# A change to a kernel

A Trainium2 kernel in raw Bass. Each change is traced through the code before it is run; then its result is given, and at the end why.

## The inputs

From the reference program:

~~~python
D_MODEL = 1024
BATCH = 1
SEQ = 256
DEPTH = 2
DEC_BATCH = 1
DEC_SEQ = 256
PAST_LEN = 128
N_EVEN = (DEPTH + 1) // 2
N_ODD = DEPTH // 2
ALPHA = (2.0 * DEPTH) ** 0.25
BETA = (8.0 * DEPTH) ** -0.25
LN_EPS = 1e-5
D_FF = 2816
CONV_W = 4
CONV_PAD_LEFT = 2
ML_WIDTH = D_MODEL
ML_HEADS = 4
ML_DH = ML_WIDTH // ML_HEADS
ML_QKV_BLOCK = 4
ML_NBLK = ML_WIDTH // ML_QKV_BLOCK
ML_CHUNK = 128
LRU_WIDTH = D_MODEL
LRU_BLOCKS = 16
LRU_BDIM = LRU_WIDTH // LRU_BLOCKS
LRU_C = 8.0
HG_HEADS = 8
HG_DH = 128
HG_WIDTH = HG_HEADS * HG_DH
HG_CHUNK = 16
RET_HEADS = 4
RET_DK = 256
RET_DV = 256
RET_QK_WIDTH = RET_HEADS * RET_DK
RET_WIDTH = RET_HEADS * RET_DV
RET_CHUNK = 128
ROPE_BASE = 10000.0
EVEN_SIZES = [ML_WIDTH, ML_WIDTH, LRU_WIDTH, LRU_WIDTH]
ODD_SIZES = [HG_WIDTH] * 5 + [RET_QK_WIDTH, RET_QK_WIDTH, RET_WIDTH, RET_WIDTH]
EVEN_IN = sum(EVEN_SIZES)
ODD_IN = sum(ODD_SIZES)
kernel_name = 'hybrid_bidir_mlstm_rglru_hgrn2_retnet_encoder'
~~~

The reference program's inputs, by name, type and shape:

~~~text
x_prompt: float32 [1, 256, 1024]
x_sample: float32 [1, 256, 1024]
ffn_a_w_in: float32 [2, 1024, 5632]
ffn_a_w_out: float32 [2, 2816, 1024]
ffn_b_w_in: float32 [2, 1024, 5632]
ffn_b_w_out: float32 [2, 2816, 1024]
ln_g: float32 [2, 3, 1024]
ln_b: float32 [2, 3, 1024]
ev_w_in: float32 [1, 1024, 4096]
ev_w_out: float32 [1, 2048, 1024]
ml_conv_w: float32 [1, 4, 1024]
ml_conv_b: float32 [1, 1024]
ml_wq: float32 [1, 256, 4, 4]
ml_wk: float32 [1, 256, 4, 4]
ml_wv: float32 [1, 256, 4, 4]
ml_w_ig: float32 [1, 2, 3072, 4]
ml_b_ig: float32 [1, 2, 4]
ml_w_fg: float32 [1, 2, 3072, 4]
ml_b_fg: float32 [1, 2, 4]
ml_norm_g: float32 [1, 1024]
lru_conv_w: float32 [1, 4, 1024]
lru_conv_b: float32 [1, 1024]
lru_w_a: float32 [1, 2, 16, 64, 64]
lru_b_a: float32 [1, 2, 1024]
lru_w_x: float32 [1, 2, 16, 64, 64]
lru_b_x: float32 [1, 2, 1024]
lru_lambda: float32 [1, 2, 1024]
od_w_in: float32 [1, 1024, 9216]
od_w_out: float32 [1, 2048, 1024]
hg_lb_logits: float32 [2, 1024]
hg_norm_g: float32 [1, 1024]
ret_norm_g: float32 [1, 1024]
~~~

## The kernel

This version passes the check below. Parts that the changes do not touch are left out, as marked.

~~~python
from contextlib import ExitStack
import concourse.bass as bass
import numpy as np
from concourse import mybir
F32 = mybir.dt.float32
F32R = mybir.dt.float32r
U8 = mybir.dt.uint8
ALU = mybir.AluOpType
ACT = mybir.ActivationFunctionType
P = 128
SEQS, L = 2, 256
T = SEQS * L
SB = L // P
NB = SEQS * SB
D = 1024
KD = D // P
FF = 2816
FT = FF // P
KH = FT // 2
DEPTH = 2
ALPHA = (2.0 * DEPTH) ** 0.25
EPS = 1e-5
IN_SLOTS, OUT_SLOTS = 2 * FT, 2 * KD
EV_SLOTS, OD_SLOTS = 4 * KD, 9 * KD
NH = 4
HT = 2
HG = 8
LEVELS = 7
BY_ACT = (0, 1, 3, 4, 6, 7)
LOW_DVE = (0, 3, 6)
POOL_SUBS = 2
PAD = 3
AHEAD = (1, 3, 4, 6)
VEC = {}
for _name, _n in (("ln_g", 6 * KD), ("ln_b", 6 * KD), ("ml_cw", 4 * KD), ("ml_cb", KD), ("ml_g", KD),
                  ("lru_cw", 4 * KD), ("lru_cb", KD), ("b_a", 2 * KD), ("b_x", 2 * KD), ("lam", 2 * KD),
                  ("lb", 2 * KD), ("hg_g", KD), ("ret_g", KD)):
    VEC[_name] = sum(n for _, n in VEC.values()), _n
NV = sum(n for _, n in VEC.values())
CON = {}
# ... lines 41 to 43 left out
NC = sum(n for _, n in CON.values())
NO = 2 * L + NH * 3 * P
def build(nc, a):
    off = [(nc.sbuf_base + 63) // 64 * 64]
    def at(name, shape, dt, where):
        return nc.alloc_sbuf_tensor_at(name, shape, dt, offset=where)
    def size(shape, dt):
        n = 1
        for s in shape[1:]:
            n *= s
        return (n * (1 if dt == U8 else 4) + 31) // 32 * 32
    def sb(name, shape, dt=F32, area=off):
        t = at("sb_" + name, shape, dt, area[0])
        area[0] += size(shape, dt)
        assert area[0] <= nc.sbuf_usable_end, (name, area[0], nc.sbuf_usable_end)
        return t
    x = sb("x", [P, KD, T])
    xh = sb("xh", [P, KD, T], F32R)
    xl = sb("xl", [P, KD, T], F32R)
    raw = sb("raw", [P, 2, KH * P])
    wh = sb("wh", [P, 2, KH * P], F32R)
    wl = sb("wl", [P, 2, KH * P], F32R)
    con = sb("con", [P, NC])
    vec = sb("vec", [P, NV])
    pmask = sb("pmask", [P, LEVELS, P], U8)
    w4 = sb("w4", [P, 3, KD, 4])
    wg = sb("wg", [P, 3 * KD, 4, NH])
    gb = sb("gb", [NH, 4])
    sel = sb("sel", [NH, NH, P])
    sp = sb("sp", [P, 3, 2 * KD])
    hbias = sb("hbias", [P, 4 * KD])
    lb = sb("lb", [P, 3, KD])
    gT = sb("gT", [P, 2, NB, NH])
    odd_area = [off[0]]
    odc = sb("odc", [P, NO], F32, odd_area)
    ev_area = [off[0]]
    negM = sb("negM", [NH, 2, T], F32, ev_area)
    thr = sb("thr", [NH, 2, T], F32, ev_area)
    free = max(odd_area[0], ev_area[0])
    fa = [free]
    hh = sb("hh", [P, FT, T], F32R, fa)
    hl = sb("hl", [P, FT, T], F32R, fa)
    sg = sb("sg", [P, 2, T], F32, fa)
    hf = sb("hf", [P, 2, T], F32, fa)
    lt = at("sb_lt", [P, 4, T], F32, fa[0] - 4 * T * 4)
# ... lines 89 to 136 left out
    TA = sb("TA", [P, 3, T], F32, ha)
    TB = sb("TB", [P, 3, T // 2], F32, ha)
    Lo = sb("Lo", [P, 2, T], F32, ha)
    Up = sb("Up", [P, 2, T], F32, ha)
    KQ = sb("KQ", [P, 2, 2, T], F32, hy)
# ... lines 142 to 158 left out
    rrec = sb("rrec", [P, T], F32, ra)
    def cn(name):
        o, n = CON[name]
        return con[:, o:o + n]
    def vc(name, i, n=1):
        return vec[:, bass.ds(VEC[name][0] + i, n)]
    ident, tri = cn("ident"), cn("tri")
    cos, sin = odc[:, 0:L], odc[:, L:2 * L]
    def seqs(ap):
        return ap.rearrange("p (s t) -> p s t", s=SEQS)
    def blocks(ap):
        return ap.rearrange("p (b t) -> p b t", b=NB)
    def halves(ap, B):
        v = ap.rearrange("p r (n two b) -> p r n two b", two=2, b=B)
        return v[:, :, :, 0, :], v[:, :, :, 1, :]
    def spread(ap, B):
        return ap[:, :, :, None].to_broadcast([P, 2, T // (2 * B), B])
    with ExitStack() as ctx:
        ps = ctx.enter_context(nc.psum_tensor("ps", [P, 8, T], F32))
        def sem(name):
            return ctx.enter_context(nc.semaphore("s_" + name))
        const_in, odd_in, out_done = sem("const_in"), sem("odd_in"), sem("out_done")
        x_in = [sem(f"x_in{k}") for k in range(KD)]
        raw_in, bd_in = [sem("raw_in0"), sem("raw_in1")], [sem("bd_in0"), sem("bd_in1")]
        hi_done, lo_done, w_used = sem("hi_done"), sem("lo_done"), sem("w_used")
        prep_d, prep_a = sem("prep_d"), sem("prep_a")
        step_done = sem("step_done")
        y_done, mean_mm, sum_done, sq_done = sem("y_done"), sem("mean_mm"), sem("sum_done"), sem("sq_done")
        var_mm, var_in, rstd_done = sem("var_mm"), sem("var_in"), sem("rstd_done")
        msq_done, m_done, sub_done = sem("msq_done"), sem("m_done"), sem("sub_done")
        x_dve, x_act, xh_done, xl_pool, xl_dve = (sem(n) for n in ("x_dve", "x_act", "xh_done", "xl_pool", "xl_dve"))
        scaled = sem("scaled")
        silu_done, glu_done, h_done = sem("silu_done"), sem("glu_done"), sem("h_done")
        um_zero, u_ev, c_lin, c_done, bd_done = sem("um_zero"), sem("u_ev"), sem("c_lin"), sem("c_done"), sem("bd_done")
        q_mm, k_mm, v_mm, q_ev, k_ev, v_ev = (sem(n) for n in ("q_mm", "k_mm", "v_mm", "q_ev", "k_ev", "v_ev"))
        vt_mm, vt_ev, gates_mm, gtok_ev, rows_mm = (sem(n) for n in ("vt_mm", "vt_ev", "gates_mm", "gtok_ev", "rows_mm"))
# ... lines 195 to 218 left out
        stages = []
# ... lines 220 to 222 left out
        MIX_EVEN, MIX_ODD = NH + KD, HG + NH
        class Slot:
            def __init__(self, n0, i, per, j):
                self.half, self.par = n0 // 2 + (per // 2) * i + j // 2, j % 2
                self.n = 2 * self.half + self.par
        block = ctx.enter_context(nc.Block())
        @block.sync
        def _(sync):
            def load(src, kt, sl):
                sync.wait_ge(hi_done, sl.n + 1)
                sync.wait_ge(lo_done, sl.n + 1)
                sync.dma_start(raw[:, sl.par, 0:kt * P], src).then_inc(raw_in[sl.par], 16)
            def stream(w, first, n, kt, n0, begun=False):
                if begun:
                    load(slot_of(w, first + 1), kt, Slot(n0, 0, 2, 1))
                with sync.Fori(int(begun), n // 2) as i:
                    for j in range(2):
                        load(slot_of(w, first + 2 * i + j), kt, Slot(n0, i, 2, j))
            def slot_of(w, n):
                return w[bass.ds(n, 1), :, :].rearrange("a p c -> (a p) c")
# ... lines 243 to 269 left out
            for k in range(KD):
                by_act = sum(m <= k for m in BY_ACT)
                if k in BY_ACT:
                    sync.wait_ge(x_act, len(BY_ACT) * (len(stages) - 1) + by_act)
                else:
                    sync.wait_ge(x_dve, (KD - len(BY_ACT)) * (len(stages) - 1) + k + 1 - by_act)
                sync.dma_start(a["out"][k, :, :], x[:, k, :]).then_inc(out_done, 16)
            sync.wait_ge(out_done, 16 * KD)
        @block.gpsimd
        def _(pool):
            pool.sem_inc(lo_done, 2)
            for t, name in ((con, "con"), (vec, "vec"), (mask_f, "pmask"), (w4, "w4"), (wg, "wg"), (gb, "gb"), (sel, "sel")):
                pool.dma_start(t[:], a[name]).then_inc(const_in, 16)
            def lo(kt, sl):
                pool.wait_ge(hi_done, sl.n + 3)
                n = kt * P
                pool.tensor_tensor(wl[:, sl.par, 0:n], raw[:, sl.par, 0:n], wh[:, sl.par, 0:n].bitcast(F32),
                                   ALU.subtract).then_inc(lo_done, 1)
            def los(n, kt, n0, last, begun=False):
                if begun:
                    lo(kt, Slot(n0, 0, 2, 2))
                with pool.Fori(int(begun), n // 2 - 1) as i:
                    for j in range(1, 3):
                        lo(kt, Slot(n0, i, 2, j))
                lo(kt, Slot(n0, n // 2 - 1, 2, 1))
                if last:
                    lo(last, Slot(n0, n // 2 - 1, 2, 2))
            def low_of_x(n):
                for k in range(KD):
                    if k not in LOW_DVE:
                        pool.wait_ge(xh_done, KD * n + k + 1)
                        pool.tensor_tensor(xl[:, k, :], x[:, k, :], xh[:, k, :].bitcast(F32),
                                           ALU.subtract).then_inc(xl_pool, 1)
            lo(KD, Slot(0, 0, 2, 0))
            low_of_x(0)
            lo(KD, Slot(0, 0, 2, 1))
            for st, (kind, n0, fi) in enumerate(stages):
# ... lines 307 to 311 left out
                    los(2 * KD, KD, n0, KD, begun=True)
                    los(2 * KD, KD, n0 + 2 * KD, KD)
                    los(OUT_SLOTS, KD, n0 + EV_SLOTS, KD if more else 0)
                else:
                    los(OD_SLOTS, KD, n0, KD, begun=True)
                    los(OUT_SLOTS, KD, n0 + OD_SLOTS, KD if more else 0)
                pool.wait_ge(m_done, st + 1)
                pool.wait_ge(sq_done, (KD - 1) * (st + 1))
                for k in range(KD - POOL_SUBS, KD):
                    pool.tensor_tensor(x[:, k, :], x[:, k, :], lt[:, 0, :], ALU.subtract).then_inc(sub_done, 1)
                if more:
                    lo(KD, Slot(stages[st + 1][1], 0, 2, 1))
                    low_of_x(st + 1)
        @block.tensor
        def _(pe):
            pe.sem_inc(w_used, 2)
            for s in (lg_mm, rvt_mm, a_pv, a_diag_mm):
                pe.sem_inc(s, 1)
            def proj(bank, kt, sl, rh, rl, start=True, stop=True):
                pe.wait_ge(hi_done, sl.n + 3)
                pe.wait_ge(lo_done, sl.n + 3)
                out = ps[:, bank, :]
                for k in range(kt):
                    w_h, w_l = (w[:, sl.par, k * P:k * P + P] for w in (wh, wl))
                    pe.matmul(out, w_l, rh(k), start=start and k == 0, stop=False)
                    pe.matmul(out, w_h, rl(k), start=False, stop=False)
                    mm = pe.matmul(out, w_h, rh(k), start=False, stop=stop and k == kt - 1)
                mm.then_inc(w_used, 1)
            def of_x(bank, sl, fresh=None):
                def x_l(k):
                    return xl[:, k, :]
                def x_h(k):
                    if fresh is not None:
                        s, n = (xl_dve, LOW_DVE) if k in LOW_DVE else (xl_pool, tuple(set(range(KD)) - set(LOW_DVE)))
                        pe.wait_ge(s, len(n) * fresh + sum(m <= k for m in n))
                    return xh[:, k, :]
                proj(bank, KD, sl, x_h, x_l)
            def ffn_in(fi, n0, st):
                with pe.Fori(0, FT // 2) as i:
                    for b in range(2):
                        pe.wait_ge(glu_done, FT * fi + 2 * i + b + 1)
                        of_x(2 * b, Slot(n0, i, 4, 2 * b), st if b == 0 else None)
                        of_x(2 * b + 1, Slot(n0, i, 4, 2 * b + 1))
            def out_phase(ln, n0, kt, parts, second_half):
                def tiles(i, first=False):
                    for b in range(2):
                        pe.wait_ge(y_done, KD * ln + 2 * i + b + 1)
                        for kh, (rh, rl) in enumerate(parts):
                            if first and b == 0 and kh == 1:
                                pe.wait_ge(*second_half)
                            proj(4 + b, kt, Slot(n0, i, 4, 2 * b + kh), rh, rl, start=kh == 0, stop=kh == 1)
                tiles(0, first=True)
                for k in range(2):
                    pe.wait_ge(y_done, KD * ln + k + 3)
                    mm = pe.matmul(ps[:, 6, :], cn("mean_256"), x[:, k, :], start=k == 0, stop=k == 1)
                mm.then_inc(mean_mm, 1)
                with pe.Fori(1, KD // 2) as i:
                    tiles(i)
                pe.wait_ge(sum_done, (KD - 1) * (ln + 1))
                pe.matmul(ps[:, 6, :], cn("mean_d"), lt[:, 0, :], start=True, stop=True).then_inc(mean_mm, 1)
                pe.wait_ge(sq_done, (KD - 1) * (ln + 1))
                pe.matmul(ps[:, 7, :], cn("mean_d"), lt[:, 1, :], start=True, stop=True).then_inc(var_mm, 1)
            def head_mean(c, bank, src, banked):
                pe.wait_ge(hv_done, c + 1)
                banked()
                for z in range(HT):
                    mm = pe.matmul(ps[:, bank, :], cn("mean_256"), src[:, z, :], start=z == 0, stop=z == HT - 1)
                mm.then_inc(hmean_mm, 1)
            def head_var(c, bank, src):
                pe.wait_ge(hsq_done, c + 1)
                for z in range(HT):
                    mm = pe.matmul(ps[:, bank, :], cn("mean_256"), src(z), start=z == 0, stop=z == HT - 1)
                mm.then_inc(hvar_mm, 1)
            def even(n0, st):
                for t in range(KD + 2):
                    if t < KD:
# ... lines 388 to 433 left out
                def keys_queries(h):
                    if h >= 1:
                        pe.wait_ge(s_done, 2 * h)
                    for q in range(SEQS):
                        for sb_ in range(SB):
                            for z in range(HT):
                                o = q * L + sb_ * P
                                mm = pe.matmul(ps[:, 6 + q, sb_ * L:(sb_ + 1) * L], k_all[:, HT * h + z, o:o + P],
                                               q_all[:, HT * h + z, q * L:(q + 1) * L],
                                               start=z == 0, stop=z == HT - 1)
                    mm.then_inc(qk_mm, 1)
# ... lines 445 to 492 left out
                def lru(i, j):
                    t = 2 * i + j
                    pe.wait_ge(lu_ev, t + 1)
                    of_x(0, Slot(n1, i, 4, 2 * j))
                    pe.wait_ge(gelu_done, t + 1)
                    of_x(1, Slot(n1, i, 4, 2 * j + 1))
                    pe.wait_ge(lx_done, t + 1)
                    pe.wait_ge(bd_in[j], 32 * (i + 1))
                    for g in range(4):
                        pe.wait_ge(lt_done, 4 * t + 1)
                        pe.matmul(ps[:, 2 + g, :], lbd[:, j, g, :], lx[:].rearrange("p s t -> p (s t)"),
                                  start=True, stop=True).then_inc(lg_mm, 1)
# ... lines 505 to 511 left out
                def front(h):
                    pe.wait_ge(a_i, h + 1)
                    for b_ in range(NB):
                        mm = pe.transpose(ps[:, 3, b_ * P:(b_ + 1) * P], hi_[:, b_ * P:(b_ + 1) * P], ident)
                    mm.then_inc(a_vt_mm, 1)
                def diag(h):
                    pe.wait_ge(a_kq, h + 1)
                    pe.wait_ge(a_off, h + 1)
                    for b_ in range(NB):
                        c = slice(b_ * P, (b_ + 1) * P)
                        mm = pe.matmul(ps[:, 5, c], ks[:, c], hq[:, c], start=True, stop=True)
                    mm.then_inc(a_diag_mm, 1)
# ... lines 524 to 526 left out
                    def nxt(k):
                        pe.wait_ge(*read[k])
                        of_x(hgrn_in[k], Slot(n0, i, 10, 5 * b + 5 + k))
# ... lines 530 to 578 left out
                    def slot(m, bank):
                        of_x(bank, Slot(n1, r, 8, m))
# ... lines 581 to 615 left out
                def turn_v(r, z):
                    pe.wait_ge(rv_ev, HT * r + z + 1)
                    pe.wait_ge(rvt_ev, HT * r + z + 1)
                    for b_ in range(NB):
                        mm = pe.transpose(ps[:, 5, b_ * P:(b_ + 1) * P], rv[:, b_ * P:(b_ + 1) * P], ident)
                    mm.then_inc(rvt_mm, 1)
# ... lines 622 to 647 left out
        def _(act):
            def split(kt, sl):
                act.wait_ge(raw_in[sl.par], 16 * (sl.half + 1))
                act.wait_ge(w_used, sl.n + 1)
                act.activation(wh[:, sl.par, 0:kt * P], raw[:, sl.par, 0:kt * P], ACT.Copy).then_inc(hi_done, 1)
            def ln_and_exp():
                act.preload_act_table_set("natural_log_exp_and_others")
            def used(sl):
                act.wait_ge(w_used, sl.n + 3)
            def ffn(fi, n0, nxt):
                def tile(i, b, after, begun=False):
                    if not begun:
                        split(KD, Slot(n0, i, 4, 2 * b + 1))
                    split(after, Slot(n0, i, 4, 2 * b + 2))
                    used(Slot(n0, i, 4, 2 * b))
                    act.wait_ge(glu_done, FT * fi + 2 * i + b + 1)
                    act.activation(sg[:, b, :], ps[:, 2 * b, :], ACT.Silu).then_inc(silu_done, 1)
# ... lines 665 to 671 left out
                out_splits(n0 + IN_SLOTS, KH, nxt)
            def out_splits(n0, kt, nxt):
                with act.Fori(0, OUT_SLOTS // 2 - 1) as i:
                    split(kt, Slot(n0, i, 2, 1))
                    split(kt, Slot(n0, i, 2, 2))
                split(kt, Slot(n0, OUT_SLOTS // 2 - 1, 2, 1))
                if nxt:
                    split(KD, Slot(n0, OUT_SLOTS // 2 - 1, 2, 2))
            def layer_norm(ln):
                ln_and_exp()
                act.wait_ge(mean_mm, 2 * ln + 2)
                act.activation(lt[:, 0, :], ps[:, 6, :], ACT.Copy).then_inc(m_done, 1)
                act.wait_ge(sq_done, (KD - 1) * (ln + 1))
                act.wait_ge(m_done, ln + 1)
                act.activation(lt[:, 2, :], lt[:, 0, :], ACT.Square).then_inc(msq_done, 1)
                act.wait_ge(var_in, ln + 1)
                act.activation(lt[:, 1, :], lt[:, 3, :], ACT.Ln).then_inc(rstd_done, 1)
                act.wait_ge(rstd_done, 2 * ln + 1)
                act.activation(lt[:, 3, :], lt[:, 1, :], ACT.Exp, scale=-0.5).then_inc(rstd_done, 1)
                if ln < len(stages) - 1:
                    split(KD, Slot(stages[ln + 1][1], 0, 2, 1))
                for k in range(KD):
                    if k in BY_ACT:
                        act.wait_ge(scaled, KD * ln + k + 1)
                        act.activation(x[:, k, :], x[:, k, :], ACT.Identity, scale=vc("ln_g", ln * KD + k),
                                       bias=vc("ln_b", ln * KD + k)).then_inc(x_act, 1)
                    if ln < len(stages) - 1:
                        if k in BY_ACT:
                            act.wait_ge(x_act, len(BY_ACT) * ln + sum(m <= k for m in BY_ACT))
                        else:
                            act.wait_ge(x_dve, (KD - len(BY_ACT)) * ln + sum(m not in BY_ACT for m in range(k + 1)))
                        act.activation(xh[:, k, :], x[:, k, :], ACT.Copy).then_inc(xh_done, 1)
            def head_square(c, src, dst):
                act.wait_ge(hcen_done, c + 1)
                act.activation(dst, src[:], ACT.Square).then_inc(hsq_done, 1)
            def head_rstd(c, r):
                ln_and_exp()
                act.wait_ge(hvar_in, c + 1)
                act.activation(r, r, ACT.Ln).then_inc(hrstd_done, 1)
                act.wait_ge(hrstd_done, 2 * c + 1)
                act.activation(r, r, ACT.Exp, scale=-0.5).then_inc(hrstd_done, 1)
            def even(n0):
                for t in range(KD + 2):
                    if t < KD:
# ... lines 716 to 720 left out
                        if t >= 2:
                            act.wait_ge(c_lin, t - 1)
                            act.wait_ge(v_mm, t - 1)
                        act.activation(um[:, t % 2, :, 2:2 + L], seqs(ps[:, t % 2, :]), ACT.Copy).then_inc(u_ev, 1)
                    if t >= 2:
                        m = t - 2
                        act.wait_ge(vt_mm, m + 1)
                        act.activation(vT[:, :, m * P:(m + 1) * P], blocks(ps[:, 5, :]), ACT.Copy).then_inc(vt_ev, 1)
                    if 1 <= t <= KD:
                        m = t - 1
                        act.wait_ge(q_mm, m + 1)
                        act.activation(q_all[:, m, :], ps[:, 2, :], ACT.Copy).then_inc(q_ev, 1)
                        act.wait_ge(k_mm, m + 1)
                        act.activation(k_all[:, m, :], ps[:, 3, :], ACT.Copy, scale=1.0 / 16.0).then_inc(k_ev, 1)
                        act.wait_ge(v_mm, m + 1)
                        act.activation(vf[:, m % 2, :], ps[:, 4, :], ACT.Copy).then_inc(v_ev, 1)
                    if t < KD:
                        act.wait_ge(c_lin, t + 1)
                        act.activation(seqs(cc[:, t % 2, :]), cv[:], ACT.Silu, bias=vc("ml_cb", t)).then_inc(c_done, 1)
                act.wait_ge(gates_mm, 1)
                act.activation(gtok[:].rearrange("p b y h -> p (b y h)"), ps[:, 6, 0:NB * 4 * NH],
                               ACT.Copy).then_inc(gtok_ev, 1)
                ln_and_exp()
                for d in range(2):
# ... lines 745 to 751 left out
                act.wait_ge(rows_a, 5)
                act.activation(g1[:], g1[:], ACT.Exp, scale=-1.0).then_inc(rows_a, 1)
                act.wait_ge(rows_a, 6)
                act.activation(g2[:], g1[:], ACT.Ln, bias=1.0).then_inc(rows_a, 1)
                act.wait_ge(gT_mm, 1)
                act.activation(gT[:].rearrange("p d b h -> p (d b h)"), ps[:, 4, 0:2 * NB * NH],
                               ACT.Copy).then_inc(gT_ev, 1)
                act.wait_ge(marg_done, 1)
                act.activation(thr[:], g1[:], ACT.Exp).then_inc(thr_done, 1)
                for h in range(NH):
                    for d in range(2):
# ... lines 763 to 791 left out
                def u(i, j):
                    split(KD, Slot(n1, i, 4, 2 * j + 1))
                    used(Slot(n1, i, 4, 2 * j))
                    act.activation(lum[:, :, 2:2 + L], seqs(ps[:, 0, :]), ACT.Copy).then_inc(lu_ev, 1)
# ... lines 796 to 829 left out
                def front(i, b):
                    h = 2 * i + b
                    used(Slot(n0, i, 10, 5 * b))
                    act.wait_ge(a_diag_mm, h + 1)
                    act.activation(hq[:], ps[:, 0, :], ACT.Sigmoid).then_inc(a_sig, 1)
                    for d in range(2):
                        used(Slot(n0, i, 10, 5 * b + 1 + d))
                        act.activation(TA[:, d, :], ps[:, 1 + d, :], ACT.Sigmoid).then_inc(a_sig, 1)
                    used(Slot(n0, i, 10, 5 * b + 4))
                    act.wait_ge(mix_done, MIX_EVEN + h - 1)
                    act.activation(hgs[:, b % 2, :], ps[:, 4, :], ACT.Sigmoid).then_inc(a_sig, 1)
                    act.activation(hi_[:], ps[:, 3, :], ACT.Copy).then_inc(a_i, 1)
                def mix(i, b, more):
                    h = 2 * i + b
                    def ahead(k):
                        split(KD, Slot(n0, i, 10, 5 * b + 5 + k + 1))
# ... lines 846 to 882 left out
                    def sl(m):
                        return Slot(n1, r, 8, m)
# ... lines 885 to 918 left out
            for k in range(KD):
                act.wait_ge(x_in[k], 16)
                act.activation(xh[:, k, :], x[:, k, :], ACT.Copy).then_inc(xh_done, 1)
            split(KD, Slot(0, 0, 2, 1))
            act.wait_ge(const_in, 16 * 7)
            lam = vc("lam", 0, 2 * KD)
            act.activation(sp[:, 1, :], lam, ACT.Abs).then_inc(prep_a, 1)
            act.wait_ge(prep_a, 1)
            act.activation(sp[:, 1, :], sp[:, 1, :], ACT.Exp, scale=-1.0).then_inc(prep_a, 1)
            act.wait_ge(prep_a, 2)
            act.activation(sp[:, 1, :], sp[:, 1, :], ACT.Ln, bias=1.0).then_inc(prep_a, 1)
            act.wait_ge(prep_d, 1)
            act.activation(lb[:, 0:2, :], lb[:, 0:2, :], ACT.Exp).then_inc(prep_a, 1)
            for st, (kind, n0, fi) in enumerate(stages):
                more = st < len(stages) - 1
# ... lines 934 to 943 left out
        def _(dve):
            steps = [0]
            def step(ins, n=None):
                steps[0] += 1
                ins.then_inc(step_done, 1)
                dve.wait_ge(step_done, steps[0] + loop[0])
            loop = [0]
            class passes:
                def __init__(self, var, n, per):
                    self.var, self.n, self.per = var, n, per
                def __enter__(self):
                    loop[0], self.at = self.per * self.var, steps[0]
                def __exit__(self, *_):
                    assert steps[0] - self.at == self.per, (steps[0] - self.at, self.per)
                    steps[0] += self.per * (self.n - 1)
                    loop[0] = 0
            def ffn(fi, n0):
                n_ = FT // 2
                with dve.Fori(0, n_) as i, passes(i, n_, 2):
                    for b in range(2):
                        j = 2 * i + b
                        dve.wait_ge(silu_done, FT * fi + j + 1)
                        dve.wait_ge(w_used, Slot(n0, i, 4, 2 * b + 1).n + 3)
                        dve.scalar_tensor_tensor(hf[:, b, :], sg[:, b, :], 0.5, ps[:, 2 * b + 1, :], ALU.mult,
                                                 ALU.mult).then_inc(glu_done, 1)
# ... lines 969 to 971 left out
                        dve.tensor_tensor(hl[:, bass.ds(j, 1), :].rearrange("p a t -> p (a t)"), hf[:, b, :],
                                          hh_j.bitcast(F32), ALU.subtract).then_inc(h_done, 1)
            def residual(ln, n0):
                S, Q, sq = (lt[:, k, :] for k in range(3))
                c = ps[:, 6, :]
                for k in range(2):
                    dve.wait_ge(w_used, Slot(n0, 0, 4, 2 * k + 1).n + 3)
                    dve.scalar_tensor_tensor(x[:, k, :], x[:, k, :], ALPHA, ps[:, 4 + k, :], ALU.mult,
                                             ALU.add).then_inc(y_done, 1)
                dve.wait_ge(mean_mm, 2 * ln + 1)
                dve.tensor_tensor(x[:, 0, :], x[:, 0, :], c, ALU.subtract)
                step(dve.tensor_tensor(x[:, 1, :], x[:, 1, :], c, ALU.subtract))
                dve.tensor_tensor(S, x[:, 0, :], x[:, 1, :], ALU.add).then_inc(sum_done, 1)
                dve.tensor_tensor(sq, x[:, 0, :], x[:, 0, :], ALU.mult)
                step(dve.tensor_tensor(Q, x[:, 1, :], x[:, 1, :], ALU.mult))
                dve.tensor_tensor(Q, Q, sq, ALU.add).then_inc(sq_done, 1)
                n_ = KD // 2 - 1
                with dve.Fori(0, n_) as i, passes(i, n_, 4):
                    for b in range(2):
                        k = 2 * i + b + 2
                        x_k = x[:, bass.ds(k, 1), :].rearrange("p a t -> p (a t)")
                        step(dve.scalar_tensor_tensor(x_k, x_k, ALPHA, c, ALU.mult, ALU.subtract))
                        dve.wait_ge(w_used, Slot(n0, i, 4, 2 * b + 5).n + 3)
                        dve.tensor_tensor(x_k, x_k, ps[:, 4 + b, :], ALU.add).then_inc(y_done, 1)
                        dve.wait_ge(y_done, KD * ln + k + 3)
                        dve.wait_ge(sum_done, (KD - 1) * ln + k - 1)
                        dve.tensor_tensor(S, S, x_k, ALU.add).then_inc(sum_done, 1)
                        dve.wait_ge(sq_done, (KD - 1) * ln + k - 1)
                        step(dve.tensor_tensor(sq, x_k, x_k, ALU.mult))
                        dve.tensor_tensor(Q, Q, sq, ALU.add).then_inc(sq_done, 1)
            def layer_norm(ln):
                def sub(k):
                    return dve.tensor_tensor(x[:, k, :], x[:, k, :], lt[:, 0, :], ALU.subtract)
                dve.wait_ge(m_done, ln + 1)
                sub(0)
                dve.wait_ge(msq_done, ln + 1)
                dve.wait_ge(var_mm, ln + 1)
                dve.scalar_tensor_tensor(lt[:, 3, :], ps[:, 7, :], EPS, lt[:, 2, :], ALU.add,
                                         ALU.subtract).then_inc(var_in, 1)
                sub(1)
                step(sub(2))
                dve.wait_ge(rstd_done, 2 * ln + 2)
                for k in range(KD):
                    if 3 <= k < KD - POOL_SUBS:
                        step(sub(k))
                    if k >= KD - POOL_SUBS:
                        dve.wait_ge(sub_done, POOL_SUBS * ln + k - (KD - POOL_SUBS) + 1)
                    dve.tensor_tensor(x[:, k, :], x[:, k, :], lt[:, 3, :], ALU.mult).then_inc(scaled, 1)
                    if k not in BY_ACT:
                        dve.wait_ge(scaled, KD * ln + k + 1)
                        dve.tensor_scalar(x[:, k, :], x[:, k, :], vc("ln_g", ln * KD + k), vc("ln_b", ln * KD + k),
                                          ALU.mult, ALU.add).then_inc(x_dve, 1)
                    if k - 2 in LOW_DVE and ln < len(stages) - 1:
                        low_of_x(ln + 1, k - 2)
                if ln < len(stages) - 1:
                    for k in range(KD - 2, KD):
                        if k in LOW_DVE:
                            low_of_x(ln + 1, k)
                dve.wait_ge(scaled, KD * (ln + 1))
            def low_of_x(n, k):
                dve.wait_ge(xh_done, KD * n + k + 1)
                dve.tensor_tensor(xl[:, k, :], x[:, k, :], xh[:, k, :].bitcast(F32), ALU.subtract).then_inc(xl_dve, 1)
            def head_cen(c, bank, v):
                dve.wait_ge(hmean_mm, c + 1)
                dve.tensor_tensor(v[:], v[:], ps[:, bank, None, :].to_broadcast([P, HT, T]),
                                  ALU.subtract).then_inc(hcen_done, 1)
            def head_norm(c, bank, v, r, g, tile, z_, yh, yl):
                dve.wait_ge(hvar_mm, c + 1)
                dve.tensor_scalar(r, ps[:, bank, :], EPS, None, ALU.add).then_inc(hvar_in, 1)
                dve.wait_ge(hrstd_done, 2 * c + 2)
                step(dve.tensor_tensor(v[:], v[:], r[:, None, :].to_broadcast([P, HT, T]), ALU.mult))
# ... lines 1043 to 1048 left out
                dve.tensor_tensor(yl[:, bass.ds(tile, HT), :], v[:], y_h.bitcast(F32),
                                  ALU.subtract).then_inc(mix_done, 1)
            def conv(src, dst, w, b, t):
                for j in range(4):
                    wj = vc(w, KD * j + t)
                    if j:
                        ins = dve.scalar_tensor_tensor(dst[:], src[:, :, j:j + L], wj, dst[:], ALU.mult, ALU.add)
                    elif b:
                        ins = dve.tensor_scalar(dst[:], src[:, :, 0:L], wj, vc(b, t), ALU.mult, ALU.add)
                    else:
                        ins = dve.tensor_scalar(dst[:], src[:, :, 0:L], wj, None, ALU.mult)
                    if j < 3:
                        step(ins)
                return ins
            def even(n0):
                dve.memset(um[:], 0.0).then_inc(um_zero, 1)
                for t in range(KD):
# ... lines 1066 to 1073 left out
                    if t >= 1:
                        dve.wait_ge(c_done, t)
                    conv(um[:, t % 2], cv, "ml_cw", None, t).then_inc(c_lin, 1)
                dve.wait_ge(rows_a, 7)
                dve.memset(one[:], 1.0)
                step(dve.scalar_tensor_tensor(gf[:], gf[:], 0.0, g2[:], ALU.min, ALU.subtract))
                def scan(dst, d0, d1, op0, op1):
                    for q in range(SEQS):
                        for d in range(2):
                            def way(t_):
                                return t_ if d == 0 else t_[:, ::-1]
                            c = slice(q * L, (q + 1) * L)
                            ins = dve.tensor_tensor_scan(way(dst[:, d, c]), way(d0(d, c)), way(d1(d, c)), 0.0, op0, op1)
                    return ins
                step(scan(g2, lambda d, c: one[:], lambda d, c: gf[:, d, c], ALU.mult, ALU.add))
                dve.tensor_tensor(gi[:], gi[:], g2[:], ALU.subtract).then_inc(g_done, 1)
                dve.wait_ge(g_done, 1)
                step(scan(g1, lambda d, c: gi[:, d, c], lambda d, c: gi[:, d, c], ALU.max, ALU.max))
# ... lines 1092 to 1139 left out
                def taps(t):
                    dve.wait_ge(lu_ev, t + 2)
                    dve.wait_ge(lg_mm, 4 * t + 1)
                    conv(lum, lx, "lru_cw", "lru_cb", t).then_inc(lx_done, 1)
# ... lines 1144 to 1159 left out
                def gated(t):
                    dve.wait_ge(lt_done, 4 * t + 5)
                    x_ = lx[:].rearrange("p s t -> p (s t)")[:, None, :].to_broadcast([P, 2, T])
                    dve.scalar_tensor_tensor(lix[:], th[:, 1, :, :], 1.0, x_, ALU.add, ALU.mult).then_inc(lix_done, 1)
                    dve.wait_ge(lix_done, t + 2)
# ... lines 1165 to 1195 left out
                    def pred(l):
                        dve.copy_predicated(hat[:, 0, :, :], pmask[:, l, None, :].to_broadcast([P, NB, P]),
                                            blocks(ps[:, 6 - l % 2, :])).then_inc(a_pred, 1)
                        dve.wait_ge(a_pred, LEVELS * h + l + 1)
# ... lines 1200 to 1240 left out
                def rope(r, bank, dst, done, m):
                    dve.wait_ge(w_used, m.n + 3)
                    t1, t2 = seqs(ps[:, bank, :]), seqs(ps[:, bank + 1, :])
                    co, si = (v[:, None, :].to_broadcast([P, SEQS, L]) for v in (cos, sin))
                    for k, (t_, v) in enumerate(((t1, co), (t2, si), (t1, si), (t2, co))):
                        ins = dve.tensor_tensor(seqs(rt[:, k, :]), t_, v, ALU.mult)
                    step(ins)
                    dve.tensor_tensor(dst[:, 0, :], rt[:, 0, :], rt[:, 1, :], ALU.subtract)
                    dve.tensor_tensor(dst[:, 1, :], rt[:, 2, :], rt[:, 3, :], ALU.add).then_inc(done, 1)
                    dve.wait_ge(done, r + 1)
# ... lines 1251 to 1305 left out
    def put(name, v):
        o, n = CON[name]
        con[:, o:o + n] = v
# ... lines 1309 to 1329 left out
        def both(diff):
            fwd = np.where(diff >= 0, np.exp(np.minimum(diff * lg[h], 0.0)), 0.0)
            bwd = np.where(diff <= 0, np.exp(np.minimum(-diff * lg[NH - 1 - h], 0.0)), 0.0)
            return (fwd + bwd) / np.sqrt(HT * P)
# ... lines 1334 to 1337 left out
    def cols(w):
        return np.asarray(w).reshape(-1, P).T
    def slots(w, kh, tiles):
        k, m = w.shape
        w = w.reshape(kh, k // P // kh, P, m // P, P).transpose(3, 0, 2, 1, 4)[tiles]
        return w.reshape(len(tiles) * kh, P, -1)
# ... lines 1344 to 1356 left out
    w4 = np.stack([v[n].reshape(KD, P, 4) for n in ("ml_wq", "ml_wk", "ml_wv")]).transpose(2, 0, 1, 3)
    wg = np.stack([v["ml_w_ig"][0, 0], v["ml_w_fg"][0, 0], v["ml_w_ig"][0, 1], v["ml_w_fg"][0, 1]], 1)
# ... lines 1359 to 1369 left out
def kernel(**inputs):
    import concourse.bacc as bacc
    from concourse.bass_utils import run_bass_kernel_spmd
    arrays = _layout(inputs)
    nc = bacc.Bacc("TRN2", target_bir_lowering=False, num_devices=1)
    aps = {k: nc.dram_tensor(k, w.shape, mybir.dt.from_np(w.dtype), kind="ExternalInput").ap()
           for k, w in arrays.items()}
    aps["out"] = nc.dram_tensor("out", (KD, P, T), F32, kind="ExternalOutput").ap()
    build(nc, aps)
    r = run_bass_kernel_spmd(nc, [arrays], core_ids=[0])
    y = r.results[0]["out"].reshape(D, SEQS, L).transpose(1, 2, 0)
    return np.ascontiguousarray(y[0:1]), np.ascontiguousarray(y[1:2])
~~~

## The check

Each version is built for the chip and then run in the instruction-level simulator with its race detector on. The run must end, and the outputs must be finite and agree with the reference within bounds. A version can fail by a data race, a semaphore race, a deadlock, NaN or inf, wrong values, a read of memory that it has not written, or a refusal by the build. The simulator fills memory that was never written with NaN and refuses most reads of bytes that still belong to an earlier tile. The race detector takes semaphore waits and drains, with what follows from them, as order. Queue order serves between TensorE's matmuls and transposes, except in the row-tile case below; on another engine it does not order a compute instruction's write after an earlier compute instruction's read, whatever the distance. It also counts as data races, when nothing orders them, two engines on one PSUM bank and 32-partition quadrant, reads included; two matmuls from different row tiles of one tiling mode into one bank and quadrant; and two Pool instructions in which different Q7 cores both read or both write the same 16 partitions, the cores being counted from each operand's start partition. A wait on an engine's compute instruction covers its earlier compute instructions. Most reads of SBUF or PSUM bytes last written under another tensor's name are refused, padding included.

## Change 1, to the kernel above

~~~diff
--- before.py
+++ after.py
@@ -27,8 +27,7 @@
 HG = 8
 LEVELS = 7
 BY_ACT = (0, 1, 3, 4, 6, 7)
-LOW_DVE = (0, 3, 6)
-POOL_SUBS = 2
+LOW_DVE = (4, 7)
 PAD = 3
 AHEAD = (1, 3, 4, 6)
 VEC = {}
@@ -57,6 +56,9 @@
         area[0] += size(shape, dt)
         assert area[0] <= nc.sbuf_usable_end, (name, area[0], nc.sbuf_usable_end)
         return t
+    w4 = sb("w4", [P, 3, KD, 4])
+    wg = sb("wg", [P, 3 * KD, 4, NH])
+    off[0] = (off[0] + 511) // 512 * 512
     x = sb("x", [P, KD, T])
     xh = sb("xh", [P, KD, T], F32R)
     xl = sb("xl", [P, KD, T], F32R)
@@ -66,8 +68,6 @@
     con = sb("con", [P, NC])
     vec = sb("vec", [P, NV])
     pmask = sb("pmask", [P, LEVELS, P], U8)
-    w4 = sb("w4", [P, 3, KD, 4])
-    wg = sb("wg", [P, 3 * KD, 4, NH])
     gb = sb("gb", [NH, 4])
     sel = sb("sel", [NH, NH, P])
     sp = sb("sp", [P, 3, 2 * KD])
@@ -79,7 +79,7 @@
     ev_area = [off[0]]
     negM = sb("negM", [NH, 2, T], F32, ev_area)
     thr = sb("thr", [NH, 2, T], F32, ev_area)
-    free = max(odd_area[0], ev_area[0])
+    free = (max(odd_area[0], ev_area[0]) + 511) // 512 * 512
     fa = [free]
     hh = sb("hh", [P, FT, T], F32R, fa)
     hl = sb("hl", [P, FT, T], F32R, fa)
@@ -185,7 +185,7 @@
         step_done = sem("step_done")
         y_done, mean_mm, sum_done, sq_done = sem("y_done"), sem("mean_mm"), sem("sum_done"), sem("sq_done")
         var_mm, var_in, rstd_done = sem("var_mm"), sem("var_in"), sem("rstd_done")
-        msq_done, m_done, sub_done = sem("msq_done"), sem("m_done"), sem("sub_done")
+        msq_done, sub_done = sem("msq_done"), sem("sub_done")
         x_dve, x_act, xh_done, xl_pool, xl_dve = (sem(n) for n in ("x_dve", "x_act", "xh_done", "xl_pool", "xl_dve"))
         scaled = sem("scaled")
         silu_done, glu_done, h_done = sem("silu_done"), sem("glu_done"), sem("h_done")
@@ -315,10 +315,6 @@
                 else:
                     los(OD_SLOTS, KD, n0, KD, begun=True)
                     los(OUT_SLOTS, KD, n0 + OD_SLOTS, KD if more else 0)
-                pool.wait_ge(m_done, st + 1)
-                pool.wait_ge(sq_done, (KD - 1) * (st + 1))
-                for k in range(KD - POOL_SUBS, KD):
-                    pool.tensor_tensor(x[:, k, :], x[:, k, :], lt[:, 0, :], ALU.subtract).then_inc(sub_done, 1)
                 if more:
                     lo(KD, Slot(stages[st + 1][1], 0, 2, 1))
                     low_of_x(st + 1)
@@ -333,18 +329,20 @@
                 out = ps[:, bank, :]
                 for k in range(kt):
                     w_h, w_l = (w[:, sl.par, k * P:k * P + P] for w in (wh, wl))
-                    pe.matmul(out, w_l, rh(k), start=start and k == 0, stop=False)
-                    pe.matmul(out, w_h, rl(k), start=False, stop=False)
-                    mm = pe.matmul(out, w_h, rh(k), start=False, stop=stop and k == kt - 1)
+                    pe.matmul(out, w_h, rh(k), start=start and k == 0, stop=False)
+                    pe.matmul(out, w_l, rh(k), start=False, stop=False)
+                    mm = pe.matmul(out, w_h, rl(k), start=False, stop=stop and k == kt - 1)
                 mm.then_inc(w_used, 1)
             def of_x(bank, sl, fresh=None):
+                def x_h(k):
+                    if fresh is not None:
+                        pe.wait_ge(xh_done, KD * fresh + k + 1)
+                    return xh[:, k, :]
                 def x_l(k):
-                    return xl[:, k, :]
-                def x_h(k):
                     if fresh is not None:
                         s, n = (xl_dve, LOW_DVE) if k in LOW_DVE else (xl_pool, tuple(set(range(KD)) - set(LOW_DVE)))
                         pe.wait_ge(s, len(n) * fresh + sum(m <= k for m in n))
-                    return xh[:, k, :]
+                    return xl[:, k, :]
                 proj(bank, KD, sl, x_h, x_l)
             def ffn_in(fi, n0, st):
                 with pe.Fori(0, FT // 2) as i:
@@ -367,10 +365,14 @@
                 mm.then_inc(mean_mm, 1)
                 with pe.Fori(1, KD // 2) as i:
                     tiles(i)
-                pe.wait_ge(sum_done, (KD - 1) * (ln + 1))
-                pe.matmul(ps[:, 6, :], cn("mean_d"), lt[:, 0, :], start=True, stop=True).then_inc(mean_mm, 1)
+                pe.wait_ge(sum_done, (KD - 2) * (ln + 1))
+                pe.matmul(ps[:, 6, :], cn("mean_d"), lt[:, 0, :], start=True, stop=False)
+                pe.wait_ge(sq_done, (KD - 1) * ln + KD - 2)
+                pe.matmul(ps[:, 7, :], cn("mean_d"), lt[:, 1, :], start=True, stop=False)
+                pe.wait_ge(y_done, KD * (ln + 1) + 2)
+                pe.matmul(ps[:, 6, :], cn("mean_d"), x[:, KD - 1, :], start=False, stop=True).then_inc(mean_mm, 1)
                 pe.wait_ge(sq_done, (KD - 1) * (ln + 1))
-                pe.matmul(ps[:, 7, :], cn("mean_d"), lt[:, 1, :], start=True, stop=True).then_inc(var_mm, 1)
+                pe.matmul(ps[:, 7, :], cn("mean_d"), lt[:, 2, :], start=False, stop=True).then_inc(var_mm, 1)
             def head_mean(c, bank, src, banked):
                 pe.wait_ge(hv_done, c + 1)
                 banked()
@@ -679,21 +681,18 @@
                     split(KD, Slot(n0, OUT_SLOTS // 2 - 1, 2, 2))
             def layer_norm(ln):
                 ln_and_exp()
+                if ln < len(stages) - 1:
+                    split(KD, Slot(stages[ln + 1][1], 0, 2, 1))
                 act.wait_ge(mean_mm, 2 * ln + 2)
-                act.activation(lt[:, 0, :], ps[:, 6, :], ACT.Copy).then_inc(m_done, 1)
-                act.wait_ge(sq_done, (KD - 1) * (ln + 1))
-                act.wait_ge(m_done, ln + 1)
-                act.activation(lt[:, 2, :], lt[:, 0, :], ACT.Square).then_inc(msq_done, 1)
+                act.activation(lt[:, 0, :], ps[:, 6, :], ACT.Square).then_inc(msq_done, 1)
                 act.wait_ge(var_in, ln + 1)
                 act.activation(lt[:, 1, :], lt[:, 3, :], ACT.Ln).then_inc(rstd_done, 1)
                 act.wait_ge(rstd_done, 2 * ln + 1)
-                act.activation(lt[:, 3, :], lt[:, 1, :], ACT.Exp, scale=-0.5).then_inc(rstd_done, 1)
-                if ln < len(stages) - 1:
-                    split(KD, Slot(stages[ln + 1][1], 0, 2, 1))
+                act.activation(ps[:, 7, :], lt[:, 1, :], ACT.Exp, scale=-0.5).then_inc(rstd_done, 1)
                 for k in range(KD):
                     if k in BY_ACT:
                         act.wait_ge(scaled, KD * ln + k + 1)
-                        act.activation(x[:, k, :], x[:, k, :], ACT.Identity, scale=vc("ln_g", ln * KD + k),
+                        act.activation(x[:, k, :], x[:, k, :], ACT.Identity,
                                        bias=vc("ln_b", ln * KD + k)).then_inc(x_act, 1)
                     if ln < len(stages) - 1:
                         if k in BY_ACT:
@@ -985,42 +984,58 @@
                 dve.tensor_tensor(sq, x[:, 0, :], x[:, 0, :], ALU.mult)
                 step(dve.tensor_tensor(Q, x[:, 1, :], x[:, 1, :], ALU.mult))
                 dve.tensor_tensor(Q, Q, sq, ALU.add).then_inc(sq_done, 1)
-                n_ = KD // 2 - 1
+                def from_c(x_k):
+                    return dve.scalar_tensor_tensor(x_k, x_k, ALPHA, c, ALU.mult, ALU.subtract)
+                def add(x_k, b, sl):
+                    dve.wait_ge(w_used, sl.n + 3)
+                    dve.tensor_tensor(x_k, x_k, ps[:, 4 + b, :], ALU.add).then_inc(y_done, 1)
+                def sums(x_k, k):
+                    dve.wait_ge(y_done, KD * ln + k + 3)
+                    dve.wait_ge(sum_done, (KD - 2) * ln + k - 1)
+                    dve.tensor_tensor(S, S, x_k, ALU.add).then_inc(sum_done, 1)
+                    dve.wait_ge(sq_done, (KD - 1) * ln + k - 1)
+                    step(dve.tensor_tensor(sq, x_k, x_k, ALU.mult))
+                    dve.tensor_tensor(Q, Q, sq, ALU.add).then_inc(sq_done, 1)
+                n_ = KD // 2 - 2
                 with dve.Fori(0, n_) as i, passes(i, n_, 4):
                     for b in range(2):
                         k = 2 * i + b + 2
                         x_k = x[:, bass.ds(k, 1), :].rearrange("p a t -> p (a t)")
-                        step(dve.scalar_tensor_tensor(x_k, x_k, ALPHA, c, ALU.mult, ALU.subtract))
-                        dve.wait_ge(w_used, Slot(n0, i, 4, 2 * b + 5).n + 3)
-                        dve.tensor_tensor(x_k, x_k, ps[:, 4 + b, :], ALU.add).then_inc(y_done, 1)
-                        dve.wait_ge(y_done, KD * ln + k + 3)
-                        dve.wait_ge(sum_done, (KD - 1) * ln + k - 1)
-                        dve.tensor_tensor(S, S, x_k, ALU.add).then_inc(sum_done, 1)
-                        dve.wait_ge(sq_done, (KD - 1) * ln + k - 1)
-                        step(dve.tensor_tensor(sq, x_k, x_k, ALU.mult))
-                        dve.tensor_tensor(Q, Q, sq, ALU.add).then_inc(sq_done, 1)
+                        step(from_c(x_k))
+                        add(x_k, b, Slot(n0, i, 4, 2 * b + 5))
+                        sums(x_k, k)
+                last = KD - 1
+                from_c(x[:, last - 1, :])
+                step(from_c(x[:, last, :]))
+                add(x[:, last - 1, :], 0, Slot(n0, n_, 4, 5))
+                sums(x[:, last - 1, :], last - 1)
+                add(x[:, last, :], 1, Slot(n0, n_, 4, 7))
+                dve.wait_ge(y_done, KD * (ln + 1) + 2)
+                dve.wait_ge(sq_done, (KD - 1) * ln + KD - 2)
+                dve.tensor_tensor(sq, x[:, last, :], x[:, last, :], ALU.mult).then_inc(sq_done, 1)
             def layer_norm(ln):
                 def sub(k):
-                    return dve.tensor_tensor(x[:, k, :], x[:, k, :], lt[:, 0, :], ALU.subtract)
-                dve.wait_ge(m_done, ln + 1)
+                    dve.tensor_tensor(x[:, k, :], x[:, k, :], ps[:, 6, :], ALU.subtract).then_inc(sub_done, 1)
+                def shift(k):
+                    dve.wait_ge(scaled, KD * ln + k + 1)
+                    dve.tensor_scalar(x[:, k, :], x[:, k, :], vc("ln_b", ln * KD + k), None,
+                                      ALU.add).then_inc(x_dve, 1)
+                dve.wait_ge(msq_done, ln + 1)
                 sub(0)
-                dve.wait_ge(msq_done, ln + 1)
                 dve.wait_ge(var_mm, ln + 1)
-                dve.scalar_tensor_tensor(lt[:, 3, :], ps[:, 7, :], EPS, lt[:, 2, :], ALU.add,
+                dve.scalar_tensor_tensor(lt[:, 3, :], ps[:, 7, :], EPS, lt[:, 0, :], ALU.add,
                                          ALU.subtract).then_inc(var_in, 1)
-                sub(1)
-                step(sub(2))
+                for k in range(1, 4):
+                    sub(k)
                 dve.wait_ge(rstd_done, 2 * ln + 2)
                 for k in range(KD):
-                    if 3 <= k < KD - POOL_SUBS:
-                        step(sub(k))
-                    if k >= KD - POOL_SUBS:
-                        dve.wait_ge(sub_done, POOL_SUBS * ln + k - (KD - POOL_SUBS) + 1)
-                    dve.tensor_tensor(x[:, k, :], x[:, k, :], lt[:, 3, :], ALU.mult).then_inc(scaled, 1)
+                    dve.wait_ge(sub_done, KD * ln + k + 1)
+                    dve.scalar_tensor_tensor(x[:, k, :], x[:, k, :], vc("ln_g", ln * KD + k), ps[:, 7, :],
+                                             ALU.mult, ALU.mult).then_inc(scaled, 1)
+                    if k + 4 < KD:
+                        sub(k + 4)
                     if k not in BY_ACT:
-                        dve.wait_ge(scaled, KD * ln + k + 1)
-                        dve.tensor_scalar(x[:, k, :], x[:, k, :], vc("ln_g", ln * KD + k), vc("ln_b", ln * KD + k),
-                                          ALU.mult, ALU.add).then_inc(x_dve, 1)
+                        shift(k)
                     if k - 2 in LOW_DVE and ln < len(stages) - 1:
                         low_of_x(ln + 1, k - 2)
                 if ln < len(stages) - 1:
~~~

### Trace

1. Inventory of the diff, in order.
   - `LOW_DVE` becomes (4, 7) and `POOL_SUBS` goes.
   - `w4` and `wg` move to the front, and `off` and `free` are rounded up to 512 bytes.
   - Semaphore `m_done` goes.
   - Pool loses its two subtractions with the waits on `m_done` and `sq_done`.
   - `proj` issues wh·rh, wl·rh, wh·rl. `of_x` waits on `xh_done` in `x_h` and on `xl_*` in `x_l`.
   - `out_phase` splits the mean (bank 6) and the variance sum (bank 7) into two matmuls each.
   - ACT `layer_norm` splits the next slot earlier, squares bank 6 into lt0, and writes rstd to bank 7.
   - DVE `residual` peels tiles 6 and 7.
   - DVE `layer_norm` reads banks 6 and 7 directly and folds in ln_g.

2. Layout. `w4` is 384 bytes and `wg` 1536; neither is aliased in the printed lines. Rounding adds under 1 KiB in all. CON and several areas are left out, so the total cannot be formed. `lt` sits at `fa[0] - 4*T*4`, which is still exactly `sg` plus `hf` (2*T*4 bytes each).

3. `LOW_DVE` = (4, 7). In DVE `layer_norm`, `k - 2 in LOW_DVE` fires at k=6 for tile 4, and the closing loop over 6, 7 fires for 7. So `xl_dve` gains 2 per stage, in order 4, 7. PE waits 2*fresh+1 at k=4 and 2*fresh+2 at k=7. Pool covers 0,1,2,3,5,6, and PE's pool target at k=6 is 6*fresh+6. The stage-0 DVE calls lie in left-out lines and are not guessed at.

4. Could DVE hang at k=6 on `xh_done` for tile 4? ACT's copies 0..4 need `scaled` for 0, 1, 3, 4 and `x_dve` for tile 2, whose `shift(2)` was issued at k=2. Tile 7 needs `x_dve` for tile 5, issued at k=5. No cycle.

5. `proj`. The first matmul carries start; the last one, wh·rl, increments `w_used`. The Trainium skill's TensorE page says matmuls complete in program order, so the wl reads are finished at that increment. `x_h` is called first and waits KD*fresh+k+1; `xh_done` gets 8 at the start and 8 per layer norm but the last from ACT alone, so the count matches. The stationary operand is guarded by `hi_done` and `lo_done` at n+3.

6. Residual counts. `sum_done`: tiles 0/1 give 1, loop tiles 2..5 give 4, tile 6 gives 1, so 6 = KD-2 per layer. The waits `(KD-2)*ln + k - 1` are 1 at k=2 and 5 at k=6. `sq_done`: 1+4+1, then 1 for tile 7, so 7 = KD-1. PE waits 7ln+6 for Q and 7(ln+1) for lt2. Both fit.
   `passes(i, n_, 4)` with n_=2: each trip has two tiles with two steps each, which is 4, so the assert holds.

7. Slots. Loop tile 2i+b+2 uses j=2b+5, unchanged. Tile 6 is `Slot(n0, 2, 4, 5)`: relative slot 8+5=13, the second half of tile 6 (12, 13). Tile 7 gives 8+7=15. `y_done` for k is 8ln+k+3, so tile 7 gives 8ln+10 = KD*(ln+1)+2, which both PE and DVE await.

8. Can PE's S matmul overwrite bank 6 while DVE reads `c`? `from_c` of tiles 6 and 7 ends in `step(...)`, before `sums(6)` raises `sum_done` to 6(ln+1), and PE waits for that. After it DVE reads only bank 5 (`add` of tile 7). The S matmul and the x7 matmul form one group in bank 6, the Q and sq matmuls one in bank 7. The skill's PSUM page puts first_mm clearing at one bank, so interleaving leaves bank 6's bits set. The mean is mean_d·(S + x7), and the second moment is mean_d·(Q + x7²): arithmetic intact.

9. sq reuse. The last square overwrites lt2, read by `Q, Q, sq` for tile 6; `dve.wait_ge(sq_done, (KD-1)*ln+KD-2)` covers that read. x7 is complete by the `y_done` wait.

10. Square into lt0. ACT waits for `mean_mm` 2ln+2, an increment after PE's read of lt0. Each layer makes two increments (mean_256, x7 matmul), so the count fits. DVE's last lt0 access precedes `sum_done`. DVE reads lt0 after `msq_done`. Var is (ps7+EPS)-mean², with one PSUM tensor input.

11. Bank 6 between ACT and DVE. DVE's first `sub(0)` now waits for `msq_done`, so ACT's read is finished. PE works on bank 7 in that interval. Bank 7: DVE's read raises `var_in`, ACT waits for it, Ln then Exp writes ps7 as fp32 after `rstd_done` 2ln+1, and DVE reads after 2ln+2. `sub(1..3)` touch bank 6 meanwhile, a different bank. Every pair is ordered.

12. Writes of x in `sub`. Tile 7 was read by PE (before `mean_mm`) and by DVE's square. PE's last matmul waits for `sq_done` 7(ln+1), and DVE waits for `var_mm` before `sub(1)`, so the square's read is covered. Tile 0's reads are covered by earlier steps and `mean_mm`. `sub_done` rises 0..7 in order: four before the loop, then `sub(k+4)`; the wait KD*ln+k+1 matches.

13. Scale. x·ln_g·rstd, then ACT Identity with bias, or `shift` after `scaled`. Tiles 2 and 5 take `shift`, so `x_dve` still gains 2. `scalar_tensor_tensor` with a [P,1] scalar is a form already used in `conv`; in0 is SBUF, in1 PSUM.

14. Banks 6 and 7 are now read until the end of layer norm. Could the next stage's PE write them early? A fresh `of_x` starts with `xh_done` for k=0 alone, but ffn writes bank 0 there. Its k=7 matmul needs `xh_done` of tile 7, behind `x_act`, behind `scaled` of tile 7, which is DVE's last read of bank 7 and follows `sub(7)`. Later PE writes to 6 or 7 (gates, `keys_queries`, `pred` banks) follow the fresh projection. The opening lines of `even` and `odd` are partly left out; `front` of odd reads banks 0 to 4 and even uses `ps[:, t % 2, :]`.

15. lt against the next names. ACT writes sg (lt0, lt1) after awaiting `scaled`, which follows DVE's `rstd_done` wait, so Exp's read of lt1 and DVE's read of lt0 are complete. hf (lt2, lt3): PE's read is closed by `var_mm`, Ln's by `rstd_done`. Next residual's S write has the same chain.

16. The earlier ACT split waits for `w_used` n0+2, the final out projection. From DVE's residual, tiles up to 7 need only `y_done`, and DVE's residual waits for nothing from ACT's layer norm. `hi_done` order is kept. Copy runs under the preloaded set, as cheap fillers are in every set. Pool's `lo` for that slot waits for `hi_done`; its `low_of_x` waits for `xh_done`, so the removed waits guarded only the removed subtractions.

17. Weighing. No printed line leaves a race, miscount or illegal operand. The riskiest new access is DVE's read of bank 7 in the scaling, with ACT having written it; `dve.wait_ge(rstd_done, 2 * ln + 2)` orders it after Exp, and `xh_done` of tile 7 keeps the next stage out. What remains is the space total and unseen lines. The forecast is a pass.

Verdict before the run: it passes the check (chance of passing: 85 in 100).

### Result

The version passed the check. It also gave the right result on a Trainium2 chip.

## Why change 1 passed

A near version failed with a data race:

~~~text
RaceCondition: Single-core race (core 0)
READ(sb_x_51) without proper synchronization with prior op WRITE(sb_x_51) which is DVE instruction #91, but this READ is only synchronized with DVE instructions through #90.
Prior Instruction I-8214 : DVE TensorTensor wait:S[s_w_used]>=R[DVE_tmp_8211] out=[dt.float32@sb_x_51_set:R[DVE_tmp_8199][[4096, 128], [1, 512]]] in=[dt.float32@sb_x_51_set:R[DVE_tmp_8199][[4096, 128], [1, 512]], dt.float32@ps_set+2048:[[4096, 128], [1, 512]]] op=AluOpType.add  update:S[s_y_done]++1
[cut]
~~~

From that version to this one:

~~~diff
--- before.py
+++ after.py
@@ -370,5 +370,5 @@
                 pe.wait_ge(sq_done, (KD - 1) * ln + KD - 2)
                 pe.matmul(ps[:, 7, :], cn("mean_d"), lt[:, 1, :], start=True, stop=False)
-                pe.wait_ge(y_done, KD * (ln + 1))
+                pe.wait_ge(y_done, KD * (ln + 1) + 2)
                 pe.matmul(ps[:, 6, :], cn("mean_d"), x[:, KD - 1, :], start=False, stop=True).then_inc(mean_mm, 1)
                 pe.wait_ge(sq_done, (KD - 1) * (ln + 1))
@@ -991,5 +991,5 @@
                     dve.tensor_tensor(x_k, x_k, ps[:, 4 + b, :], ALU.add).then_inc(y_done, 1)
                 def sums(x_k, k):
-                    dve.wait_ge(y_done, KD * ln + k + 1)
+                    dve.wait_ge(y_done, KD * ln + k + 3)
                     dve.wait_ge(sum_done, (KD - 2) * ln + k - 1)
                     dve.tensor_tensor(S, S, x_k, ALU.add).then_inc(sum_done, 1)
@@ -1011,5 +1011,5 @@
                 sums(x[:, last - 1, :], last - 1)
                 add(x[:, last, :], 1, Slot(n0, n_, 4, 7))
-                dve.wait_ge(y_done, KD * (ln + 1))
+                dve.wait_ge(y_done, KD * (ln + 1) + 2)
                 dve.wait_ge(sq_done, (KD - 1) * ln + KD - 2)
                 dve.tensor_tensor(sq, x[:, last, :], x[:, last, :], ALU.mult).then_inc(sq_done, 1)
~~~

The place most easily broken is the moved and rewritten `y_done` waits. `out_phase` waits for `KD * ln + 2 * i + b + 1` before tile 2i+b writes bank 4+b, and tile 2 reuses tile 0's bank. So the count runs two ahead of the finished tiles; the increment that sets this start is not printed, but the unchanged wait `KD * ln + k + 3` before the mean_256 matmul of tile k agrees. Tile k is finished at 8ln+k+3, tile 7 at 8ln+10, which is `KD * (ln + 1) + 2`.

The near version waited for `KD * ln + k + 1` in `sums`, which tile k-2 already meets. Its message names the register-addressed `add` from `ps_set+2048` (bank 4, an even tile of the loop) that raises `s_y_done`, and a read of x ordered only through DVE #90, one instruction short of #91. The reader is likely the `S, S, x_k` add in `sums`; the message does not name it. The same shortfall stood before PE's matmul on `x[:, KD - 1, :]` and before the last square. Those two on their own were not run.

The rule comes from the message and the check: a read on the same engine, here VectorE, needs a wait or an explicit drain that covers the write. The Trainium skill's VectorE page likewise says the DRAIN does not make a same-engine read-after-write safe.

The trace in hindsight. The forecast was right. Step 7 decided it: "tile 7 gives 8ln+10 = KD*(ln+1)+2, which both PE and DVE await". Recounted, that holds, and so do the 6 and 7 increments per layer of step 6 and slots 13 and 15. Step 7 took the offset of 3 as given and did not derive the two extra counts, whose increment is not printed; the near version shows that this offset is what matters. Step 3 left the stage-0 DVE calls open, step 14 the opening of `even` and `odd`, and step 2 the space total; the pass settles these for the build and the simulator, and the separate chip run gave the right result.

To carry over. When a wait on a semaphore with a head start is moved or rewritten for a peeled loop tile, recount from an unchanged wait which increment it really covers, also when reader and writer share VectorE.
